# A change to a kernel

A Trainium2 kernel in Tile. Each change is traced through the code before it is run; then its result is given, and at the end why.

## The inputs

From the reference program:

~~~python
D_MODEL = 2048
BATCH = 1
SEQ = 256
DEPTH = 1
GRID_W = 64
CTX_LEN = 256
NORM_EPS = 1e-6
RW_HEADS = 16
RW_HEAD_DIM = 64
RW_WIDTH = RW_HEADS * RW_HEAD_DIM
RW_DECAY_RANK = 96
RW_ICLR_RANK = 96
RW_GATE_RANK = 64
RW_GN_EPS = 64e-5
RW_COLS = 3 * RW_WIDTH + 2 * RW_DECAY_RANK + 2 * RW_ICLR_RANK + RW_GATE_RANK
RW_SPLITS = (RW_WIDTH, 2 * RW_WIDTH, 3 * RW_WIDTH, 3 * RW_WIDTH + 2 * RW_DECAY_RANK,
             3 * RW_WIDTH + 2 * RW_DECAY_RANK + 2 * RW_ICLR_RANK)
GDN_HEADS = 8
GDN_HEAD_DIM = 128
GDN_WIDTH = GDN_HEADS * GDN_HEAD_DIM
GDN_CONV = 5
GDN_CHUNK = 64
GDN_CONV_COLS = 3 * GDN_WIDTH
GDN_AB_COLS = 4 * GDN_HEADS
GATE_COLS = 2 * D_MODEL
IN_SPLITS = (RW_COLS, RW_COLS + GDN_CONV_COLS, RW_COLS + GDN_CONV_COLS + GDN_WIDTH,
             RW_COLS + GDN_CONV_COLS + GDN_WIDTH + GDN_AB_COLS)
N_IN = IN_SPLITS[-1] + GATE_COLS
FFN_HIDDEN = -(-8 * D_MODEL // (3 * 256)) * 256
HEAD_DIM = 64
GROUP_HEADS = 8
GROUP_WIDTH = GROUP_HEADS * HEAD_DIM
def setup_inputs(seed=0):
    out = dict(first_inputs(seed))
    for name, value in second_inputs(seed + 1).items():
        if name != "x":
            out[name + "_2"] = value
    return out
def setup_inputs(seed=0):
    import zlib
    import numpy as np
    out = dict(_drawn_inputs(seed))
    spreads = {}
    factors = {'rw_w2': 7.681,
     'rw_k_k': 3.855,
     'rw_k_a': 2.811,
     'rw_ln_w': 4.012,
     'rw_ln_b': 28.598,
     'gdn_norm_w': 3.425,
     'mla_q_norm_2': 3.514,
     'swa_sinks_2': 6.815}
    for name, (base, spread) in spreads.items():
        noise = np.random.default_rng([zlib.crc32(name.encode()), seed]).standard_normal(out[name].shape)
        drawn = base * np.exp(spread * noise) if base else spread * noise
        out[name] = jnp.asarray(drawn.astype(out[name].dtype))
    for name, factor in factors.items():
        out[name] = (out[name] * factor).astype(out[name].dtype)
    return out
~~~

## The kernel

This version passes the check below. Parts that the changes do not touch are left out, as marked.

~~~python
import math
from contextlib import ExitStack
import numpy as np
import concourse.bass as bass
from concourse import mybir
F32 = mybir.dt.float32
F32R = mybir.dt.float32r
AF = mybir.ActivationFunctionType
ALU = mybir.AluOpType
AX = mybir.AxisListType
PSUM = bass.MemoryType.PSUM
DRAM = bass.MemoryType.DRAM
D = 2048
T = 256
EPS = 1e-6
# ... lines 16 to 40 left out
    half = p // 64
# ... lines 42 to 59 left out
    half = p // 64
# ... lines 61 to 67 left out
    same = half[:, None] == half[None, :]
# ... lines 69 to 77 left out
    sm = np.ones((128, 8, 64))
# ... lines 79 to 84 left out
    half = p // 64
    same = half[:, None] == half[None, :]
# ... lines 87 to 102 left out
    oh = (np.arange(32)[:, None] == bucket[None, :]).astype(np.float32)
    c.add("onehot", oh)
    nm = np.zeros((16, 511))
# ... lines 106 to 139 left out
CB = constants_b()
# ... lines 141 to 143 left out
def pack(i):
# ... lines 145 to 220 left out
    of = np.cumsum([0, 384, 128, 32, 512, 512, 512, 8, 512, 128, 128, 128, 128, 128, 128, 24, 512, 128, 128])
# ... lines 222 to 249 left out
    o["wup2"] = blk(g["w_up_2"][0])
    wd2 = g["w_down_2"][0]
    o["wdn2"] = np.ascontiguousarray(np.stack([blk(wd2[:4096]), blk(wd2[4096:])], 0))
    VEC.clear()
    VEC.update(v.pos)
# ... lines 255 to 263 stand in the diff
RINGS = dict(kv=3, r=2, b2=12, b1=3, k2=25, k1=7, s2=2, s1=3, sh=4)
class Body:
    def __init__(self, ctx, tc, a, out, dbg=None):
        self.ctx, self.tc, self.nc, self.a, self.out, self.dbg = ctx, tc, tc.nc, a, out, dbg or {}
        self.nid, self.banks = 0, None
        self.cst = ctx.enter_context(tc.tile_pool(name="cst", bufs=1))
        self.psum(g=3, m=2, s=2, y=1)
        self.dr = ctx.enter_context(tc.tile_pool(name="dr", bufs=1, space=DRAM))
    def psum(self, **banks):
        if self.banks is not None:
            self.banks.close()
        self.banks = self.ctx.enter_context(ExitStack())
        for t, n in banks.items():
            setattr(self, "p" + t, self.banks.enter_context(self.tc.tile_pool(name=self.nm("p" + t), bufs=n, space=PSUM)))
    def nm(self, s):
        self.nid += 1
        return f"{s}_{self.nid}"
# ... lines 281 to 283 left out
    def C(self, name, rows=128):
        if name in C1.pos:
            lo, hi = C1.pos[name]
            return self.c1[:rows, lo:hi]
        lo, hi = CB.pos[name]
        return self.cb[:rows, lo:hi]
    def V(self, name, i=None):
        lo, hi = VEC[name]
        return self.vec[:, lo:hi] if i is None else self.vec[:, lo + i : lo + i + 1]
    def gbank(self):
        return self.pg.tile([128, 512], F32, tag="g", name=self.nm("g"))
    def mbank(self):
        return self.pm.tile([128, 512], F32, tag="m", name=self.nm("m"))
    def sbank(self):
        return self.ps.tile([128, 512], F32, tag="s", name=self.nm("s"))
# ... lines 299 to 303 left out
    def pieces(self, wap, nk):
        kp = self.kp
        for k0 in range(0, nk, kp):
            n = min(kp, nk - k0)
            raw = self.st.tile([128, kp, 128], F32, tag="raw", name=self.nm("raw"), bufs=self.nraw)
            hi = self.st.tile([128, kp, 128], F32R, tag="wh", name=self.nm("wh"), bufs=self.nhi)
            lo = self.st.tile([128, kp, 128], F32R, tag="wl", name=self.nm("wl"), bufs=self.nhi)
# ... lines 311 to 321 left out
        def alloc(self, shape, n="t"):
            return self.bp.tile(shape, F32, tag=tag, name=self.nm(n), bufs=RINGS[tag])
        return alloc
    kv = ring("kv")
# ... lines 326 to 329 left out
    def gemm(self, wap, nk, segs, kofs=0, start=True, stop=True):
        for _ in self.gemm_steps(wap, nk, segs, kofs, start, stop):
            pass
    def fill(self, n):
        for _ in range(n):
            next(self.filler, None)
    def gemm_steps(self, wap, nk, segs, kofs=0, start=True, stop=True):
        mm = self.nc.tensor.matmul
        for k0, n, hi, lo in self.pieces(wap, nk):
            for k in range(n):
                for out, xh, xl, fb in segs:
# ... lines 341 to 345 left out
                    mm(out, hi[:, k, :], xl[:, kk, :], start=False, stop=sp, skip_group_check=True)
            yield
    def setup(self):
        nc, a = self.nc, self.a
        self.vec = self.cst.tile([128, a["vec"].shape[1]], F32, name="vec")
        self.c1 = self.cst.tile([128, a["c1"].shape[1]], F32, name="c1")
        nc.sync.dma_start(self.vec, a["vec"])
        cs = self.cst.tile([128, 32], F32, name="cs")
        th = self.cst.tile([128, 32], F32, name="cth")
        lo, _ = VEC["c"]
        cv = self.vec[:, lo : lo + 32]
        nc.scalar.activation(th, cv, AF.Tanh, scale=0.5)
# ... lines 358 to 370 stand in the diff
        self.coef = self.cst.tile([128, 7, n], F32, name="coef")
        nc.vector.tensor_scalar(self.coef[:, 0], mu, -1.0, 1.0, op0=ALU.mult, op1=ALU.add)
        for q, nme in enumerate(("c0", "c1", "c2", "c3", "even", "odd")):
            nc.vector.tensor_scalar_mul(self.coef[:, 1 + q], mu, self.C(nme))
        vh = self.cst.tile([128, 32], F32, name="vh")
        lo, _ = VEC["w0"]
        nc.vector.tensor_scalar_mul(vh, self.vec[:, lo : lo + 32], -1.0)
        self.w0n, self.a0n = vh[:, 0:16], vh[:, 16:32]
        ka = self.cst.tile([128, 3, 8], F32, name="ka")
        nc.vector.tensor_copy(ka[:, 0], self.V("k_a"))
# ... lines 381 to 388 stand in the diff
            for ss in range(2):
                w = self.a["wada1"][2 * j + ss]
                pt = self.sbank()
# ... lines 392 to 404 stand in the diff
                for q in range(4):
                    mm(pc[:, 2 * q : 2 * q + 2], row[:, q * 128 : q * 128 + 128], self.C("sel", 4),
                       start=q == 0, stop=q == 3, skip_group_check=True)
                lo_, _ = VEC["b_ada"]
                b0 = lo_ + (16 if ss == 0 else 0) + 4 * j
                dst = self.mod1[:, ss, 4 * j : 4 * j + 4, :]
                nc.vector.tensor_tensor(
                    dst, pc[:, 0:8].rearrange("p (q u) -> p q u", u=2),
                    self.vec[:, b0 : b0 + 4].unsqueeze(2).to_broadcast([128, 4, 2]), op=ALU.add)
                if ss == 0:
# ... lines 415 to 421 stand in the diff
            acc = self.cst.tile([128, 512], F32, tag="acc", name=self.nm("acc"), bufs=1)
            k = 0
            while k < 16:
                n = min(self.kp // 4, 16 - k)
                raw = self.st.tile([128, self.kp, 128], F32, tag="raw", name=self.nm("ada"), bufs=self.nraw)
                raw = raw[:, 0 : 4 * n].rearrange("p (n a) b -> p n (a b)", n=n)
                nc.sync.dma_start(raw, self.a["wada2"][q, :, k : k + n, :])
                for u in range(n):
                    sc = self.silc[:, k : k + 1]
                    if k == 0:
                        nc.vector.tensor_scalar_mul(acc, raw[:, u], sc)
# ... lines 433 to 436 left out
                if k == 16:
                    pc = self.mbank()
                    for u in range(4):
                        mm(pc[:, u : u + 1], acc[:, u * 128 : u * 128 + 128], self.C("one"), start=u == 0, stop=u == 3,
                           skip_group_check=True)
# ... lines 442 to 457 left out
    def rsqrt(self, pool, out, src, scale, eps, extra=0.0):
        self.nc.scalar.activation(out, src, AF.Ln, bias=eps, scale=scale)
        self.nc.scalar.activation(out, out, AF.Exp, bias=extra, scale=-0.5)
    def logistic(self, out, src, bias=0.0):
        act = self.nc.scalar.activation
        act(out, src, AF.Exp, bias=bias, scale=-1.0)
        act(out, out, AF.Ln, bias=self.C("one"))
        act(out, out, AF.Exp, scale=-1.0)
    def phase_a(self):
# ... lines 467 to 497 stand in the diff
        co = lambda r: self.coef[:, r, ci : ci + 1]
        n = T if lat_only else 2 * T
        nc.scalar.activation(xs[:, :n], p[:, :n], AF.Copy, scale=co(0))
        xg = xs[:, 0:T].rearrange("p (r w) -> p r w", w=64)
        pg = p[:, 0:T].rearrange("p (r w) -> p r w", w=64)
        def add(o, i, r):
            nc.vector.scalar_tensor_tensor(o, i, co(r), o, op0=ALU.mult, op1=ALU.add)
# ... lines 505 to 511 left out
    def tri_inverse(self, nt, TT):
        nc, mm = self.nc, self.nc.tensor.matmul
# ... lines 514 to 524 left out
        nc.vector.transpose(
            nl.rearrange("p a (m u) -> p a m u", u=2),
            nb.rearrange("p m x -> p x m").unsqueeze(3).to_broadcast([128, 32, 16, 2]))
        tl = self.b2([128, 32, 16], "tl")
        tmp = self.b2([128, 32, 16], "tlt")
        u = self.C("unit")
        nc.vector.tensor_copy(tl, bass.AP(u.tensor, u.offset + 30, [u.ap[0], [1, 32], [-2, 16]]))
        for j in range(31):
            n, r = j // 2 + 1, 31 - j
            nc.vector.tensor_mul(
# ... lines 535 to 542 stand in the diff
        pp = self.sbank().rearrange("p (m c) -> p m c", c=32)
        for m in range(16):
            d, c = divmod(m, 8)
            for h in range(2):
                q0, q1 = slice(64 * h, 64 * h + 32), slice(64 * h + 32, 64 * h + 64)
                n = nt(d, h)
                if d == 0:
                    mm(pp[q1, m, :], n[q0, c, 32:64], v2[q0, m, :], start=True, stop=True, skip_group_check=True)
                else:
                    mm(pp[q0, m, :], n[q1, c, 0:32], v1[q1, m, :], start=True, stop=True, skip_group_check=True)
# ... lines 553 to 576 left out
        for i, pt in enumerate(low):
# ... lines 578 to 592 left out
        nc, mm = self.nc, self.nc.tensor.matmul
# ... lines 594 to 602 left out
        pt = self.mbank()
# ... lines 604 to 606 left out
    def rwkv_prep(self, s):
        nc, mm, C = self.nc, self.nc.tensor.matmul, self.C
# ... lines 609 to 622 left out
        pt = self.mbank().rearrange("p (c v) -> p c v", v=64)
# ... lines 624 to 630 left out
        sq = self.b2([128, 512], "sq")
        nc.scalar.activation(sq, k, AF.Square, scale=self.V("k_k", s))
        pt = self.mbank()
# ... lines 634 to 642 left out
        def direction(d):
            tw = self.rwkv_low(s, d, lw, gate)
            yield
            cs = self.b2([128, 512], "cs")
# ... lines 647 to 677 left out
            for h in range(2):
                i = slice(64 * h, 64 * h + 64)
                pt = self.mbank().rearrange("p (g c t) -> p g c t", g=2, c=4)
                for c in range(4):
                    mm(pt[:, :, c, :], bk[i, c, h : h + 2, :], krd[i, c, :, :], start=c == 0, stop=c == 3,
                       skip_group_check=True)
                nc.vector.tensor_mul(gk[h][:, 0:4, :], pt[:, 0], ms.to_broadcast([128, 4, 64]))
                nc.vector.tensor_mul(gr[:, h], pt[:, 1], mi.to_broadcast([128, 4, 64]))
            for h in range(2):
                i = slice(64 * h, 64 * h + 64)
                pt = self.mbank()[:, 0:256].rearrange("p (c t) -> p c t", c=4)
                for c in range(4):
                    mm(pt[:, c, :], bk[i, 4 + c, h : h + 2, :], kcd[i, c, :], start=c == 0, stop=c == 3,
                       skip_group_check=True)
# ... lines 692 to 695 left out
            for h in range(2):
                i, n = slice(64 * h, 64 * h + 64), slice(64 - 64 * h, 128 - 64 * h)
                for c in range(8):
                    mm(pt[i, self.step(c, d), :], gk[h][n, c, :], stk[h][n, c, :], start=True, stop=True,
                       skip_group_check=True)
# ... lines 701 to 703 left out
            for h in range(2):
                i = slice(64 * h, 64 * h + 64)
                pt = self.mbank().rearrange("p (c t) -> p c t", t=64)
# ... lines 707 to 714 left out
                nc.gpsimd.tensor_add(kds, kds, u[:, 0:T])
                nc.vector.tensor_copy(ec[:, :, 1:2], ext[:, ::-1, 0:1])
# ... lines 717 to 724 stand in the diff
        pt = self.sbank()
        mm(pt[:, 0:T], C("bo"), r, start=True, stop=True)
# ... lines 727 to 733 left out
    def rwkv_scan(self, t):
        nc, mm, C = self.nc, self.nc.tensor.matmul, self.C
# ... lines 736 to 739 left out
        for st in range(8):
# ... lines 741 to 743 left out
            lo_c, up = min(cc), cc[0] < cc[1]
# ... lines 745 to 791 left out
        pt = self.sbank()
        mm(pt[:, 0:T], C("bo"), y, start=True, stop=True)
        nc.vector.scalar_tensor_tensor(y, pt[:, 0:T], -1.0 / 64, y, op0=ALU.mult, op1=ALU.add)
        sq = self.s1([128, T], "ysq")
        nc.scalar.activation(sq, y, AF.Square)
        pt = self.sbank()
# ... lines 798 to 804 left out
    def gdn_gates(self, x):
        nc, mm, C, gp = self.nc, self.nc.tensor.matmul, self.C, self.xf
# ... lines 807 to 832 left out
        for nme, dst in (("tri", self.gc), ("tail", tail)):
            pt = self.mbank()[:, 0:64].rearrange("p (b c) -> p b c", c=16)
            for d in range(2):
                m = C("tri%d" % d) if nme == "tri" else G(f"tail{d}")
                mm(pt[:, :, 8 * d : 8 * d + 8], m, self.g[:, :, 8 * d : 8 * d + 8], start=d == 0, stop=d == 1,
                   skip_group_check=True)
# ... lines 839 to 844 left out
        pt = self.mbank()[:, 0:128].rearrange("p (h b c) -> p h b c", h=2, c=16)
# ... lines 846 to 863 left out
        nc, mm, C = self.nc, self.nc.tensor.matmul, self.C
# ... lines 865 to 967 left out
    def gdn_scan(self, t):
        nc, mm, C = self.nc, self.nc.tensor.matmul, self.C
# ... lines 970 to 974 left out
        for st in range(8):
# ... lines 976 to 981 left out
            if S is not None:
                x = self.s1([128, 2, 128], "x0")
                px = self.sbank()[:, 0:256].rearrange("p (h v) -> p h v", h=2)
                for hp in range(2):
                    for d in range(2):
                        r = slice(64 * pf[d], 64 * pf[d] + 64)
                        mm(px[r, hp, :], t["kn"][hp][:, cc[d] * 64 : cc[d] * 64 + 64], S[:, hp, d, :], start=True, stop=True,
                           skip_group_check=True)
# ... lines 990 to 1006 left out
            if lat:
                vb = self.s1([128, 2, 128], "vb")
                for hp in range(2):
                    nc.scalar.activation(vb[:, hp], pu[:, hp], AF.Copy,
                                         scale=self.sc[:, 1, w_, bl, 2 * g + hp : 2 * g + hp + 1])
            if st < 7:
                S2 = self.s2([128, 2, 2, 128], "S")
                for d in range(2):
# ... lines 1015 to 1020 left out
                    else:
                        for hp in range(2):
                            col = 8 * d + 2 * g + hp
# ... lines 1024 to 1034 left out
        sq = self.s2([128, 512], "osq")
        nc.scalar.activation(sq, O, AF.Square)
        pt = self.sbank()
        mm(pt, C("ones"), sq, start=True, stop=True)
        self.rsqrt(None, sq, pt, 1.0 / 128, C("eps"))
        y = self.s2([128, 512], "o")
        nc.vector.scalar_tensor_tensor(y, O, self.V("gnw"), sq, op0=ALU.mult, op1=ALU.mult)
# ... lines 1042 to 1044 left out
    def gate_cols(self):
        for j in range(16):
            pt = self.gbank()
            for i in range(2):
                yield from self.gemm_steps(self.a["wigt"][j, i], 16, [(pt[:, i * T : i * T + T], *self.xl, i == 0)])
# ... lines 1050 to 1055 stand in the diff
            nc.vector.tensor_add(out, y, x)
        else:
            nc.vector.scalar_tensor_tensor(out, y, scale, x, op0=ALU.mult, op1=ALU.add)
        for a, w in ((acc, 1.0), (acc2, self.V("final_norm_w", j))):
            if a is None:
                continue
            sq = self.sm.tile([128, T], F32, tag="sq", name=self.nm("sq"), bufs=2)
            nc.scalar.activation(sq, out, AF.Square, scale=w)
            if j == 0:
                nc.vector.tensor_copy(a, sq)
            else:
                nc.vector.tensor_add(a, a, sq)
    def sqrt_ready(self, acc):
        t = self.sm.tile([128, 1], F32, tag="one", name=self.nm("one"), bufs=1)
        self.nc.scalar.activation(t, acc[:, 0:1], AF.Sqrt)
# ... lines 1071 to 1077 stand in the diff
            nc.tensor.matmul(p2[:, 0:T], self.C("ones"), acc2, start=True, stop=True)
            r1 = self.sm.tile([128, T], F32, tag="rstd1", name=self.nm("r1"), bufs=1)
            nc.scalar.activation(r1, pt[:, 0:T], AF.Identity, bias=self.C("deps"), scale=EPS)
            nc.vector.tensor_add(r1, p2[:, 0:T], r1)
            nc.scalar.activation(r, r1, AF.Sqrt, scale=1.0 / D)
            nc.vector.reciprocal(r, r)
            last = nc.scalar.activation(r1, pt[:, 0:T], AF.Sqrt, bias=self.C("eps"), scale=1.0 / D)
            with self.tc.issue_after(last.ins):
                nc.scalar.preload_act_table_set("natural_log_exp_and_others")
            nc.vector.reciprocal(r1, r1)
            return r, r1
# ... lines 1089 to 1109 stand in the diff
        ol = om.tile([128, 16, T], F32R, name="ol")
        for k in range(0, 16, 2):
            raw = self.kv([128, 2, T], "oraw")
            nc.gpsimd.dma_start(raw, self.oab[:, k : k + 2])
            nc.scalar.activation(oh[:, k : k + 2], raw, AF.Copy)
            nc.vector.tensor_sub(ol[:, k : k + 2], raw, oh[:, k : k + 2])
        return oh, ol
    def merge(self, oh, ol, mm_):
# ... lines 1118 to 1120 left out
        for j in range(16):
            gt = self.sm.tile([128, 2, T], F32, tag="gt", name=self.nm("gt"), bufs=2)
            nc.gpsimd.dma_start(gt, self.gts[:, j])
            pt = self.gbank()
            self.gemm(self.a["wm"][j][:, 0:8], 8, [(pt[:, 0:T], oh, ol, True)])
            self.gemm(self.a["wm"][j][:, 8:16], 8, [(pt[:, T:], oh, ol, False)], kofs=8)
            nc.vector.tensor_mul(gt, gt, pt.rearrange("p (i t) -> p i t", i=2))
            m = self.sm.tile([128, T], F32, tag="hn", name=self.nm("m"), bufs=3)
            nc.vector.tensor_add(m, gt[:, 0], gt[:, 1])
# ... lines 1130 to 1144 stand in the diff
                nc.vector.tensor_mul(t, t, pt[:, T:])
                nc.scalar.activation(ah[:, f, :], t, AF.Copy)
                nc.vector.tensor_sub(al[:, f, :], t, ah[:, f, :])
            self.ada_to(256)
            for j in range(16):
                pt = self.gbank()
                if half and j == 12:
# ... lines 1152 to 1165 stand in the diff
                nc.scalar.activation(ah[:, f, :], t, AF.Copy)
                nc.vector.tensor_sub(al[:, f, :], t, ah[:, f, :])
            for j in range(16):
                pt = self.gbank()
# ... lines 1170 to 1186 stand in the diff
    def col(self, i, rows=128):
# ... lines 1188 to 1196 stand in the diff
        for b in range(2):
            self.nc.tensor.transpose(pt[:, b, :], src[:, 128 * b : 128 * b + 128], self.C("ident"))
        self.nc.scalar.activation(dst, pt, AF.Copy)
    def attn_head(self, ob, h, qT, kT, v, scale, bias, rs, sink=None, fq=None, fk=None):
        nc, mm, ap = self.nc, self.nc.tensor.matmul, self.ap
        ps = self.mbank()
        e = fk is None
        mm(ps[:, 0:128], qT[:, 0:128], kT[:, 0:128], start=True, stop=e, skip_group_check=True)
        mm(ps[:, 128:384], qT[:, 128:256], kT, start=False, stop=e, skip_group_check=True)
        if fk is not None:
            sel, fc = fk
            mm(ps[:, 0:128], sel, fc[:, 0:128], start=False, stop=True, skip_group_check=True)
# ... lines 1209 to 1237 left out
    def o_half(self):
        self.oT = [self.ot.tile([128, 8, T], F32R, tag=f"oT{i}", name=self.nm("oT"), bufs=2) for i in range(2)]
# ... lines 1240 to 1254 left out
            f = self.sm.tile([128, T], F32, tag="hn", name=self.nm("gf"), bufs=3)
# ... lines 1256 to 1258 left out
    def normed(self, ob, rs, tag="og"):
        og = self.ap.tile([128, 2, 512], F32, tag=tag, name=self.nm(tag), bufs=1)
        for b in range(2):
            self.nc.vector.tensor_mul(og[:, b].rearrange("p (h v) -> p h v", v=64), ob[b],
                                      rs[:, b].unsqueeze(2).to_broadcast([128, 8, 64]))
        return og
    def sigmoid(self, out, src, scale=1.0):
        nc = self.nc
        nc.vector.tensor_scalar(out, src, -scale, 80.0, op0=ALU.mult, op1=ALU.min)
        nc.scalar.activation(out, out, AF.Exp)
        nc.vector.tensor_scalar(out, out, 1.0, None, op0=ALU.add)
        nc.vector.reciprocal(out, out)
    def mla_in(self):
        nc, mm, ap, C = self.nc, self.nc.tensor.matmul, self.ap, self.C
        def lat_norm(tag, chunks, w, dim):
            x = self.mp.tile([128, len(chunks), T], F32, name=tag)
# ... lines 1275 to 1283 stand in the diff
            for n in range(len(chunks)):
                nc.vector.scalar_tensor_tensor(x[:, n], x[:, n], self.V(w, n), r, op0=ALU.mult, op1=ALU.mult)
# ... lines 1286 to 1292 stand in the diff
        nc.vector.tensor_mul(self.kpe[p, 0], ps[0:32], cos[0:32])
        nc.vector.tensor_mul(self.kpe[p, 1], ps[p], sin[p])
# ... lines 1295 to 1297 left out
        nc.scalar.activation(x[f, 0], ps[f], AF.Identity, bias=self.V("foxb")[f])
        nc.scalar.activation(x[f, 1], x[f, 0], AF.Abs)
        nc.scalar.activation(x[f, 1], x[f, 1], AF.Exp, scale=-1.0)
        nc.scalar.activation(x[f, 1], x[f, 1], AF.Ln, bias=C("one")[f])
        nc.vector.scalar_tensor_tensor(x[f, 0], x[f, 0], 0.0, x[f, 1], op0=ALU.min, op1=ALU.subtract)
# ... lines 1303 to 1315 left out
        nc, mm, ap = self.nc, self.nc.tensor.matmul, self.ap
# ... lines 1317 to 1326 left out
            wq = self.mp.tile([128, 3, 128], F32, tag="wuq", name=self.nm("wuq"), bufs=2)
# ... lines 1328 to 1367 left out
    def kv_group(self, ki, vi, tag):
        k = self.fcopy("k" + tag, self.col(ki))
        vt = self.ap.tile([128, 2, 128], F32, tag="v" + tag, name=self.nm("v" + tag), bufs=1)
        self.tok_major(vt, self.fcopy("vf", self.col(vi), bufs=2))
        return k, vt
    def nsa(self):
        nc, mm, ap, C = self.nc, self.nc.tensor.matmul, self.ap, self.C
        pe = self.np.tile([128, 160], F32, name="cpe")
        nc.sync.dma_start(pe, self.a["cpe"])
        gl = []
# ... lines 1378 to 1384 stand in the diff
                nc.scalar.activation(kc[0:64, g], ps[r], AF.Copy)
                nc.vector.tensor_copy(kc[64:128, g, 0 : T - 1], ps[r, 1:T])
            pc = self.mbank()
            for l in range(16):
                mm(pc[0:64, 0:30].rearrange("p (g c) -> p g c", g=2), w1[:, l, :], kc[:, :, 2 * l : 2 * l + 225 : 16],
                   start=l == 0, stop=l == 15, skip_group_check=True)
            for l in range(16):
                mm(pc[0:64, 30:31], w1[:, l, :], pe[:, 16 * kv + l : 16 * kv + l + 1], start=False, stop=l == 15,
                   skip_group_check=True)
# ... lines 1394 to 1426 left out
        for b in range(2):
            for h in range(8):
                qq, r = hd(h)
                mm(pc[h // 4][:, b, h % 4, 0:15], qq[r, 128 * b : 128 * b + 128], kcm[r, h // 4, :], start=True, stop=True,
                   skip_group_check=True)
        s = self.np.tile([128, 2, 8, 16], F32, name="cs")
# ... lines 1433 to 1447 left out
        og = self.np.tile([128, 2, 512], F32, tag="on", name=self.nm("on"), bufs=1)
        gate = self.tokm[:, :, 8:32].rearrange("p b (h i) -> p b h i", i=3)
        pt = self.mbank()[:, 0:256].rearrange("p (b q) -> p b q", b=2)
# ... lines 1451 to 1469 left out
    def swa(self):
# ... lines 1471 to 1473 left out
        q = [self.fcopy(f"q{i}", self.col(29 + i), 0.125) for i in range(4)]
        ob, rs = self.obanks(), ap.tile([128, 2, 8], F32, tag="rs", name=self.nm("rs"), bufs=2)
        for h in range(8):
            r = slice(64 * (h // 4), 64 * (h // 4) + 64)
            vv = [v[:, b, 64 * (h // 4) : 64 * (h // 4) + 64] for b in range(2)]
# ... lines 1479 to 1491 stand in the diff
        self.oab = self.dr.tile([128, 16, T], F32, name="oab")
        self.gts = self.dr.tile([128, 16, 2, T], F32, name="gts")
        self.low = self.dr.tile([128, 4, 512], F32, name="low")
        self.rel = self.dr.tile([16, 128, 384], F32, name="rel")
        self.filler = self.gate_cols()
        self.nfill = 0
        self.ada, self.ada_done, self.ada_rate, self.credit = self.ada2(), 0, 0.0, 0.0
        right = ExitStack()
        st_b = right.enter_context(pool("stb", side="right"))
        self.stream(st_b, 4, NRAW, NHI)
        self.xlat = right.enter_context(pool("xlat", side="right"))
        xcs = ExitStack()
# ... lines 1504 to 1510 stand in the diff
            self.gdn_gates(x0)
# ... lines 1512 to 1515 left out
            for s in range(8):
                self.nfill = FILL[0]
                t = self.rwkv_prep(s)
                self.nfill = 0
# ... lines 1520 to 1530 left out
            oh, ol = self.o_load(om)
        stc = self.ctx.enter_context(pool("stc"))
# ... lines 1533 to 1537 left out
        self.sm = self.ctx.enter_context(pool("sm"))
# ... lines 1539 to 1541 left out
        acc = xp.tile([128, T], F32, name="ssq")
        acc2 = xp.tile([128, T], F32, name="ssq2")
        self.wfa = xp.tile([128, 16], F32, name="wfa")
        nc.vector.tensor_mul(self.wfa, self.V("final_norm_w"), self.V("norm_attn"))
        nc.sync.dma_start(x, a["xT"])
        for j in range(16):
            pt = self.gbank()
            self.gemm(a["wout"][j], 16, [(pt[:, 0:T], mh, ml, True)])
            if j % 4 == 0:
                self.ada_to(4 * j + 16)
            if j == 12:
                self.sqrt_ready(acc)
# ... lines 1554 to 1572 stand in the diff
                self.snk = self.wp.tile([128, 2, 8], F32, name="snk")
                nc.sync.dma_start(self.snk[:, 0], a["sinks"][0].partition_broadcast(128))
# ... lines 1575 to 1579 left out
                for k in range(16):
                    nc.vector.scalar_tensor_tensor(x[:, k, :], x[:, k, :], self.V("final_norm_w", k), r1, op0=ALU.mult, op1=ALU.mult)
                self.fox()
                oT = self.oT
                self.tap("oT0", self.oT[0])
                self.o_half()
                with pool("np") as self.np:
# ... lines 1587 to 1600 stand in the diff
            if k % 4 == 3:
                nc.sync.dma_start(self.out[:, k - 3 : k + 1, :], x[:, k - 3 : k + 1, :])
def kernel(**inputs):
# ... lines 1604 to 1608 left out
    aps = {n: nc.dram_tensor(f"in_{n}", v.shape, F32, kind="ExternalInput").ap() for n, v in arrays.items()}
    out = nc.dram_tensor("out_0_dram", (128, 16, T), F32, kind="ExternalOutput").ap()
    with _tile.TileContext(nc) as tc:
        with ExitStack() as ctx:
# ... lines 1613 to 1616 left out
~~~

## The check

Each version is built for the chip and then run in the instruction-level simulator with its race detector on. The run must end, and the outputs must be finite and agree with the reference within bounds. A version can fail by a data race, a semaphore race, a deadlock, NaN or inf, wrong values, a read of memory that it has not written, or a refusal by the build. The simulator fills memory that was never written with NaN and refuses most reads of bytes that still belong to an earlier tile. Tile gives a tile its slot at its first write; tiles of one tag take their slots in the order in which the code first writes them, while other ready work may be reordered; a deadlock over slots is found when the kernel is built. The race detector takes semaphore waits and drains, with what follows from them, as order. Queue order serves between TensorE's matmuls and transposes, except in the row-tile case below; on another engine it does not order a compute instruction's write after an earlier compute instruction's read, whatever the distance. It also counts as data races, when nothing orders them, two engines on one PSUM bank and 32-partition quadrant, reads included; two matmuls from different row tiles of one tiling mode into one bank and quadrant; and two Pool instructions in which different Q7 cores both read or both write the same 16 partitions, the cores being counted from each operand's start partition. A wait on an engine's compute instruction covers its earlier compute instructions. Most reads of SBUF or PSUM bytes last written under another tensor's name are refused, padding included.

## Change 1, to the kernel above

~~~diff
--- before.py
+++ after.py
@@ -255,9 +255,11 @@
     return o
 VEC = {}
 ORDER = [0, 0, 1, 0, 1, 0, 1, 0, 0, 1, 1, 1]
-FILL = (1, (0,) * 8)
+FILL = (0, (0,) * 8)
+FORD = (0, 0, 1, 1, 1, 1, 1, 1, 1, 1, 0, 0)
 ADA = (0.3, 0.35, 0.6, 0.4, 0.52, 0.38)
 ARING = (8, 4, 3)
+AFULL = (2, 5)
 PS1, PS2, PS3 = None, dict(g=3, m=3, s=2), None
 NRAW, NHI = 4, 3
 CRAW, CHI = 4, 3
@@ -358,13 +360,18 @@
         nc.vector.scalar_tensor_tensor(cs, th, 1.0, cv, op0=ALU.add, op1=ALU.mult)
         nc.vector.tensor_scalar_mul(cs, cs, 0.5)
         self.silc = cs
+        self.silk = cs.rearrange("p (u k) -> p k u", u=2)
         self.cst4 = self.cst.tile([128, 16, 4], F32R, name="cst4")
         csv = cs.rearrange("p (u k) -> p k u", u=2)
         nc.scalar.activation(self.cst4[:, :, 0:2], csv, AF.Copy)
         nc.vector.tensor_sub(self.cst4[:, :, 2:4], csv, self.cst4[:, :, 0:2])
         nc.sync.dma_start(self.c1, a["c1"])
         self.cb = self.xlat.tile([128, a["cb"].shape[1]], F32, name="cb")
-        nc.sync.dma_start(self.cb, a["cb"])
+        self.mod1 = self.cst.tile([128, 2, 16, 2], F32, name="mod1")
+        self.mod2 = self.cst.tile([128, 64], F32, name="mod2")
+    def shift_coefs(self):
+        nc = self.nc
+        nc.sync.dma_start(self.cb, self.a["cb"])
         n = 28
         lo, _ = VEC["mu_k"]
         mu = self.vec[:, lo : lo + n]
@@ -381,8 +388,6 @@
         nc.vector.tensor_scalar(ka[:, 1], self.V("k_a"), -1.0, 1.0, op0=ALU.mult, op1=ALU.add)
         nc.vector.tensor_scalar_mul(ka[:, 2], self.V("r_k"), 0.5)
         self.ka = ka
-        self.mod1 = self.cst.tile([128, 2, 16, 2], F32, name="mod1")
-        self.mod2 = self.cst.tile([128, 64], F32, name="mod2")
     def ada1(self):
         nc, mm = self.nc, self.nc.tensor.matmul
         for j in range(4):
@@ -392,13 +397,20 @@
                 for k0 in range(0, 16, 2):
                     raw = self.tmp.tile([128, 2, 512], F32, tag="araw", name=self.nm("araw"), bufs=ARING[0])
                     nc.sync.dma_start(raw, w[:, k0 : k0 + 2, :])
+                    if k0 // 2 in AFULL:
+                        for k in range(2):
+                            mm(pt[:2, :], self.silk[:, k0 + k, :], raw[:, k, :], start=False, stop=False,
+                               skip_group_check=True)
+                        continue
                     hi = self.tmp.tile([128, 2, 512], F32R, tag="awh", name=self.nm("awh"), bufs=ARING[1])
                     lo = self.tmp.tile([128, 2, 512], F32R, tag="awl", name=self.nm("awl"), bufs=ARING[2])
                     nc.scalar.activation(hi, raw, AF.Copy)
                     nc.vector.tensor_sub(lo, raw, hi)
                     for k in range(2):
-                        mm(pt[:4, :], self.cst4[:, k0 + k, :], hi[:, k, :], start=k0 + k == 0, stop=False)
-                        mm(pt[:4, :], self.cst4[:, k0 + k, :], lo[:, k, :], start=False, stop=k0 + k == 15)
+                        mm(pt[:4, :], self.cst4[:, k0 + k, :], hi[:, k, :], start=k0 + k == 0, stop=False,
+                           skip_group_check=True)
+                        mm(pt[:4, :], self.cst4[:, k0 + k, :], lo[:, k, :], start=False, stop=k0 + k == 15,
+                           skip_group_check=True)
                 row = self.tmp.tile([4, 512], F32, tag="row", name=self.nm("row"), bufs=2)
                 nc.scalar.activation(row, pt[:4, :], AF.Copy)
                 pc = self.mbank()
@@ -415,7 +427,7 @@
                     lo_, _ = VEC["norm1_w"]
                     nw = self.vec[:, lo_ + 4 * j : lo_ + 4 * j + 4].unsqueeze(2).to_broadcast([128, 4, 2])
                     nc.vector.scalar_tensor_tensor(dst, dst, 1.0, nw, op0=ALU.add, op1=ALU.mult)
-            yield j
+                yield
     def ada2(self):
         nc, mm = self.nc, self.nc.tensor.matmul
         for q in range(16):
@@ -467,31 +479,37 @@
         nc, mm = self.nc, self.nc.tensor.matmul
         self.xl = [self.xlat.tile([128, 16, T], F32R, name=f"xlat{i}") for i in range(2)]
         self.xc = [self.xctx.tile([128, 16, T], F32R, name=f"xctx{i}") for i in range(2)]
+        ada = self.ada1()
+        next(ada)
         raw = [self.tmp.tile([128, 16, T], F32, name=f"xin{i}") for i in range(2)]
-        for r, n in zip(raw, ("xT", "ctxT")):
-            nc.sync.dma_start(r, self.a[n])
         pt = self.mbank()
         for k in range(16):
             sq = self.tmp.tile([128, 512], F32, tag="sq", name=self.nm("sq"), bufs=2)
-            for i in range(2):
+            for i, n in enumerate(("xT", "ctxT")):
+                if k % 4 == 0:
+                    nc.sync.dma_start(raw[i][:, k : k + 4], self.a[n][:, k : k + 4])
                 nc.scalar.activation(sq[:, i * T : i * T + T], raw[i][:, k, :], AF.Square)
             mm(pt, self.C("ones"), sq, start=k == 0, stop=k == 15)
         rstd = self.tmp.tile([128, 512], F32, name="rstd1")
         self.rsqrt(None, rstd, pt, 1.0 / D, self.C("eps"))
         low = [self.gbank() for _ in range(3)] + [self.py.tile([128, 512], F32, tag="y", name=self.nm("g"))]
-        for j in self.ada1():
+        for j in range(4):
+            next(ada)
+            if j == 3:
+                self.shift_coefs()
             for k in range(4 * j, 4 * j + 4):
                 for i, (xh, xl) in enumerate((self.xl, self.xc)):
                     t = self.tmp.tile([128, T], F32, tag="hn", name=self.nm("hn"), bufs=3)
-                    nc.vector.tensor_mul(t, raw[i][:, k, :], rstd[:, i * T : i * T + T])
-                    nc.scalar.activation(t, t, AF.Identity, bias=self.mod1[:, 1, k, i : i + 1],
-                                         scale=self.mod1[:, 0, k, i : i + 1])
-                    nc.scalar.activation(xh[:, k, :], t, AF.Copy)
-                    nc.vector.tensor_sub(xl[:, k, :], t, xh[:, k, :])
+                    b = self.mod1[:, 1, k, i : i + 1]
+                    nc.vector.scalar_tensor_tensor(t, raw[i][:, k, :], self.mod1[:, 0, k, i : i + 1],
+                                                   rstd[:, i * T : i * T + T], op0=ALU.mult, op1=ALU.mult)
+                    nc.scalar.activation(xh[:, k, :], t, AF.Identity, bias=b)
+                    nc.vector.scalar_tensor_tensor(xl[:, k, :], t, b, xh[:, k, :], op0=ALU.add, op1=ALU.subtract)
             for i, pt in enumerate(low):
                 self.gemm(self.a["wi0"][i][:, 4 * j : 4 * j + 4], 4,
                           [(pt[:, 0:T], *self.xl, True), (pt[:, T:], *self.xc, False)], kofs=4 * j,
                           start=j == 0, stop=j == 3)
+            next(ada, None)
         return low
     def shift_mix(self, xs, p, ci, lat_only=False):
         nc = self.nc
@@ -535,8 +553,8 @@
                 tmp[:, :r, :n], nl[:, j + 1 :, j : j + 1].to_broadcast([128, r, n]),
                 tl[:, j : j + 1, :n].to_broadcast([128, r, n]))
             nc.vector.tensor_add(tl[:, j + 1 :, :n], tl[:, j + 1 :, :n], tmp[:, :r, :n])
-            if self.nfill and j % 4 == 3:
-                self.fill(self.nfill)
+            if self.nfill and j % self.nfill == self.nfill - 1:
+                self.fill(1)
         v1, v2 = nb, tmp.rearrange("p a c -> p (a c)").rearrange("p (m c) -> p m c", c=32)
         nc.vector.transpose(v2.rearrange("p m (c u) -> p c m u", u=2), tl.rearrange("p a c -> p c a"))
         nc.vector.transpose(v1, v2)
@@ -717,8 +735,9 @@
             t["kr"][d], t["kc"][d], t["GR"][d], t["bkT"][d] = krd, kcd, gr, bt
             yield
         D = [direction(d) for d in range(2)]
-        for d in ORDER:
+        for d, n in zip(ORDER, FORD):
             next(D[d])
+            self.fill(n)
         t["TT"] = TT = [self.k2([128, 8, 64], "TT") for _ in range(2)]
         self.tri_inverse(lambda d, h: GK[d][h], TT)
         nc.vector.scalar_tensor_tensor(r, r, self.ka[:, 2, s : s + 1], kds, op0=ALU.mult, op1=ALU.mult)
@@ -1050,6 +1069,12 @@
             t = self.b2([128, 2, T], "gt")
             self.logistic(t, pt.rearrange("p (i t) -> p i t", i=2))
             self.nc.gpsimd.dma_start(self.gts[:, j], t)
+    def split(self, hl, k, x, w):
+        nc = self.nc
+        nc.scalar.activation(hl[0][:, k, :], x, AF.Copy, scale=w)
+        nc.vector.scalar_tensor_tensor(hl[1][:, k, :], x, w, hl[0][:, k, :], op0=ALU.mult, op1=ALU.subtract)
+    def hl(self, name):
+        return [self.hlp.tile([128, 16, T], F32R, tag=f"hl{i}", name=self.nm(name)) for i in range(2)]
     def resid(self, y, j, scale, x, out, acc, acc2=None):
         nc = self.nc
         if scale is None:
@@ -1071,7 +1096,7 @@
     def rms(self, acc, acc2=None):
         nc = self.nc
         pt = self.mbank()
-        r = self.sm.tile([128, T], F32, tag="rstd", name=self.nm("rstd"), bufs=1)
+        r = self.sm.tile([128, T], F32, tag="rstd" if acc2 is None else "ur", name=self.nm("rstd"), bufs=1)
         nc.tensor.matmul(pt[:, 0:T], self.C("ones"), acc, start=True, stop=True)
         if acc2 is not None:
             p2 = self.mbank()
@@ -1089,21 +1114,14 @@
         nc.scalar.activation(r, pt[:, 0:T], AF.Sqrt, bias=self.C("eps"), scale=1.0 / D)
         nc.vector.reciprocal(r, r)
         return r
-    def norm(self, pool, x, r, w, shift=None, name="h"):
+    def norm(self, hl, x, r, w, shift):
         nc = self.nc
-        hi = pool.tile([128, 16, T], F32R, name=self.nm(name + "h"))
-        lo = pool.tile([128, 16, T], F32R, name=self.nm(name + "l"))
         for k in range(16):
             t = self.sm.tile([128, T], F32, tag="hn", name=self.nm("hn"), bufs=3)
             nc.vector.scalar_tensor_tensor(t, x[:, k, :], w[:, k : k + 1], r, op0=ALU.mult, op1=ALU.mult)
-            if shift is None:
-                nc.scalar.activation(hi[:, k, :], t, AF.Copy)
-                nc.vector.tensor_sub(lo[:, k, :], t, hi[:, k, :])
-            else:
-                b = shift[:, k : k + 1]
-                nc.scalar.activation(hi[:, k, :], t, AF.Identity, bias=b)
-                nc.vector.scalar_tensor_tensor(lo[:, k, :], t, b, hi[:, k, :], op0=ALU.add, op1=ALU.subtract)
-        return hi, lo
+            b = shift[:, k : k + 1]
+            nc.scalar.activation(hl[0][:, k, :], t, AF.Identity, bias=b)
+            nc.vector.scalar_tensor_tensor(hl[1][:, k, :], t, b, hl[0][:, k, :], op0=ALU.add, op1=ALU.subtract)
     def o_load(self, om):
         nc = self.nc
         oh = om.tile([128, 16, T], F32R, name="oh")
@@ -1130,15 +1148,18 @@
             nc.scalar.activation(mh[:, j, :], m, AF.Copy)
             nc.vector.tensor_sub(ml[:, j, :], m, mh[:, j, :])
         return mh, ml
-    def ffn1(self, hh, hl, x, fp, acc, acc2):
+    def ffn1(self, h, x, fp, acc, acc2):
         nc = self.nc
+        u = None
         for half in range(2):
+            if half:
+                self.rel_rows(fp)
             ah = fp.tile([128, 22, T], F32R, tag="ah", name=self.nm("ah"), bufs=1)
             al = fp.tile([128, 22, T], F32R, tag="al", name=self.nm("al"), bufs=1)
             for f in range(22):
                 pt = self.gbank()
                 for i in range(2):
-                    self.gemm(self.a["wgu"][22 * half + f, i], 16, [(pt[:, i * T : i * T + T], hh, hl, i == 0)])
+                    self.gemm(self.a["wgu"][22 * half + f, i], 16, [(pt[:, i * T : i * T + T], *h, i == 0)])
                 t = self.sm.tile([128, T], F32, tag="hn", name=self.nm("si"), bufs=3)
                 nc.scalar.activation(t, pt[:, 0:T], AF.Tanh, scale=0.5)
                 nc.vector.scalar_tensor_tensor(t, t, 1.0, pt[:, 0:T], op0=ALU.add, op1=ALU.mult)
@@ -1152,14 +1173,18 @@
                     self.sqrt_ready(acc)
                 self.gemm(self.a["wdn"][half, j], 22, [(pt[:, 0:T], ah, al, True)])
                 self.resid(pt[:, 0:T], j, self.mod2[:, 48 + j : 49 + j], x[:, j, :], x[:, j, :], *((acc, acc2) if half else (None,)))
-    def ffn2(self, hh, hl, x, fp, acc):
+                if half:
+                    u = u or self.hl("u")
+                    self.split(u, j, x[:, j, :], self.wfa[:, j : j + 1])
+        return u
+    def ffn2(self, h, x, fp, acc, r2):
         nc = self.nc
         for half in range(2):
             ah = fp.tile([128, 32, T], F32R, tag="ah", name=self.nm("ah"), bufs=1)
             al = fp.tile([128, 32, T], F32R, tag="al", name=self.nm("al"), bufs=1)
             for f in range(32):
                 pt = self.gbank()
-                self.gemm(self.a["wup2"][32 * half + f], 16, [(pt[:, 0:T], hh, hl, True)])
+                self.gemm(self.a["wup2"][32 * half + f], 16, [(pt[:, 0:T], *h, True)])
                 t = self.sm.tile([128, T], F32, tag="hn", name=self.nm("si"), bufs=3)
                 nc.scalar.activation(t, pt[:, 0:T], AF.Relu)
                 nc.vector.tensor_mul(t, t, t)
@@ -1170,17 +1195,19 @@
                 if half and j == 12:
                     self.sqrt_ready(acc)
                 self.gemm(self.a["wdn2"][half, j], 32, [(pt[:, 0:T], ah, al, True)])
-                self.resid(pt[:, 0:T], j, None, x[:, j, :], x[:, j, :], acc if half else None)
+                t = self.sm.tile([128, T], F32, tag="hn", name=self.nm("y"), bufs=3)
+                nc.vector.tensor_mul(t, pt[:, 0:T], r2)
+                self.resid(t, j, None, x[:, j, :], x[:, j, :], acc if half else None)
     def rel_rows(self, pool):
         nc = self.nc
-        c2 = pool.tile([128, 1022], F32, name="c2r")
+        oh, e = (pool.tile([128, 512], F32, name=n) for n in ("onehot", "relrow"))
         lo, _ = C2.pos["onehot"]
-        nc.sync.dma_start(c2, self.a["c2"][:, lo : lo + 1022])
+        nc.sync.dma_start(oh[0:32, 0:511], self.a["c2"][0:32, lo : lo + 511])
+        nc.sync.dma_start(e[0:16, 0:511], self.a["c2"][0:16, lo + 511 : lo + 1022])
         pt = self.mbank()
-        nc.tensor.matmul(pt[:16, 0:511], self.V("relb")[0:32], c2[0:32, 0:511], start=True, stop=True)
-        e = pool.tile([16, 511], F32, name="relrow")
-        nc.vector.tensor_add(e, pt[:16, 0:511], c2[0:16, 511:1022])
-        nc.gpsimd.dma_start(self.rel, e[:, 0:384].unsqueeze(1).to_broadcast([16, 128, 384]))
+        nc.tensor.matmul(pt[:16, 0:511], self.V("relb")[0:32], oh[0:32, 0:511], start=True, stop=True)
+        nc.vector.tensor_add(e[0:16, 0:511], pt[:16, 0:511], e[0:16, 0:511])
+        nc.gpsimd.dma_start(self.rel, e[0:16, 0:384].unsqueeze(1).to_broadcast([16, 128, 384]))
     def D2(self, name, rows=slice(0, 128)):
         lo, hi = C2.pos[name]
         return self.c2[rows, lo - 1022 : hi - 1022]
@@ -1188,9 +1215,9 @@
         pt = self.gbank()
         self.gemm(self.a["wi2"][i], 16, [(pt[:, 0:T], *self.u, True)])
         return pt[:, 0:T]
-    def fcopy(self, tag, ps, scale=1.0, shape=None, bufs=1):
+    def fcopy(self, tag, ps, scale=1.0, bufs=1):
         t = self.ap.tile([128, T], F32, tag=tag, name=self.nm(tag), bufs=bufs)
-        self.nc.scalar.activation(t, ps, AF.Copy, scale=scale)
+        self.nc.vector.scalar_tensor_tensor(t, ps, scale, self.ur, op0=ALU.mult, op1=ALU.mult)
         return t
     def tok_major(self, dst, src):
         pt = self.mbank()[:, 0:256].rearrange("p (b f) -> p b f", b=2)
@@ -1275,9 +1302,9 @@
             pt = self.mbank()
             for n, i in enumerate(chunks):
                 ps = self.col(i)
-                nc.vector.tensor_copy(x[:, n], ps)
+                nc.vector.tensor_mul(x[:, n], ps, self.ur)
                 sq = self.sm.tile([128, T], F32, tag="sq", name=self.nm("sq"), bufs=2)
-                nc.scalar.activation(sq, ps, AF.Square)
+                nc.scalar.activation(sq, x[:, n], AF.Square)
                 mm(pt[:, 0:T], C("ones"), sq, start=n == 0, stop=n == len(chunks) - 1)
             r = self.sm.tile([128, T], F32, tag="rstd", name=self.nm("rstd"), bufs=1)
             self.rsqrt(None, r, pt[:, 0:T], 1.0 / dim, C("eps"))
@@ -1286,7 +1313,7 @@
             return x
         self.ckv = lat_norm("ckv", [0], "kvn", 128)
         self.cq = lat_norm("cq", [1, 2, 3], "qn", 384)
-        ps = self.col(4)
+        ps = self.fcopy("vf", self.col(4), bufs=2)
         cos, sin = self.D2("cos"), self.D2("sin")
         self.kpe = self.mp.tile([128, 2, T], F32, name="kpe")
         p = slice(64, 96)
@@ -1378,7 +1405,7 @@
         for kv in range(2):
             w1 = self.np.tile([128, 16, 64], F32, tag="cw1", name=self.nm("cw1"), bufs=1)
             nc.sync.dma_start(w1, self.a["cw1"][:, kv * 1024 : kv * 1024 + 1024].rearrange("p (l e) -> p l e", l=16))
-            ps = self.col(5 + kv)
+            ps = self.fcopy("vf", self.col(5 + kv), bufs=2)
             kc = self.np.tile([128, 2, T], F32, tag="kc2", name=self.nm("kc2"), bufs=1)
             for g in range(2):
                 r = slice(64 * g, 64 * g + 64)
@@ -1479,13 +1506,13 @@
             self.attn_head(ob, h, q[h % 4][r], k[r], vv, 1.0, rb[:, h], rs,
                            sink=(self.snk[:, 0, h : h + 1], self.snk[:, 1, h : h + 1]))
         self.group_out(3, self.normed(ob, rs))
-    def proj2(self, half, oT, x, acc):
+    def proj2(self, half, oT, x, acc=None, h=None):
         for j in range(16):
             pt = self.gbank()
-            if half and j == 8:
-                self.sqrt_ready(acc)
             self.gemm(self.a["wout2"][half, j], 8, [(pt[:, 0:T], *oT, True)])
             self.resid(pt[:, 0:T], j, None, x[:, j, :], x[:, j, :], acc)
+            if h is not None:
+                self.split(h, j, x[:, j, :], self.V("norm_mlp", j))
     def run(self):
         nc, tc, a = self.nc, self.tc, self.a
         pool = lambda name, bufs=1, side=None: tc.tile_pool(name=name, bufs=bufs, side=side)
@@ -1504,7 +1531,6 @@
         self.xctx = xcs.enter_context(pool("xctx", side="right"))
         self.setup()
         with pool("tmp") as self.tmp:
-            self.rel_rows(self.tmp)
             low = self.phase_a()
         with pool("xf") as self.xf, pool("bp") as self.bp:
             x0 = self.rwkv_lora(low)
@@ -1554,19 +1580,20 @@
             self.resid(pt[:, 0:T], j, self.mod2[:, j : j + 1], x[:, j, :], x[:, j, :], acc)
         right.close()
         self.tap("x1", x)
+        self.hlp = self.ctx.enter_context(pool("hl"))
         with pool("f1") as fp:
             self.ada_to(192)
             self.ada_rate = ADA[5]
-            hh, hl = self.norm(fp, x, self.rms(acc), self.mod2[:, 32:48], self.mod2[:, 16:32])
+            h = self.hl("h")
+            self.norm(h, x, self.rms(acc), self.mod2[:, 32:48], self.mod2[:, 16:32])
             if PS1:
                 self.psum(**PS1)
-            self.ffn1(hh, hl, x, fp, acc, acc2)
+            self.u = self.ffn1(h, x, fp, acc, acc2)
         self.tap("x2", x)
-        with pool("up") as up, pool("oT") as self.ot:
+        with pool("oT") as self.ot:
             if PS2:
                 self.psum(**PS2)
-            r, r1 = self.rms(acc, acc2)
-            self.u = self.norm(up, x, r, self.wfa, name="u")
+            self.ur, r1 = self.rms(acc, acc2)
             with pool("wp") as self.wp, pool("ap") as self.ap:
                 self.c2 = self.wp.tile([128, a["c2"].shape[1] - 1022], F32, name="c2")
                 nc.sync.dma_start(self.c2, a["c2"][:, 1022:])
@@ -1587,14 +1614,19 @@
                     self.nsa()
                     self.swa()
             self.tap("oT1", self.oT[0])
-            self.proj2(0, oT, x, None)
-            self.proj2(1, self.oT, x, acc)
+            self.proj2(0, oT, x)
+            h = self.hl("v")
+            self.proj2(1, self.oT, x, acc, h)
         self.tap("x3", x)
         with pool("f2") as fp:
-            hh, hl = self.norm(fp, x, self.rms(acc), self.V("norm_mlp"), name="v")
             if PS3:
                 self.psum(**PS3)
-            self.ffn2(hh, hl, x, fp, acc)
+            pt = self.mbank()
+            nc.tensor.matmul(pt[:, 0:T], self.C("ones"), acc, start=True, stop=True)
+            r2 = self.sm.tile([128, T], F32, tag="rstd1", name="r2", bufs=1)
+            nc.vector.tensor_scalar(r2, pt[:, 0:T], 1.0 / D, EPS, op0=ALU.mult, op1=ALU.add)
+            nc.vector.reciprocal(r2, r2)
+            self.ffn2(h, x, fp, acc, r2)
         r = self.rms(acc)
         for k in range(16):
             nc.vector.scalar_tensor_tensor(x[:, k, :], x[:, k, :], self.V("final2", k), r, op0=ALU.mult, op1=ALU.mult)
~~~

### Trace

1. Hunks in order.
- Constants: `FILL` becomes `(0, ...)`; new `FORD` and `AFULL`.
- `setup`: new view `silk`; the `cb` load and the coefficients move to `shift_coefs`; `mod1`/`mod2` are allocated earlier.
- `ada1`: chunks 2 and 5 are multiplied as fp32 into `pt[:2]`; one yield per `ss`.
- `phase_a`: generator order, chunked `raw` loads, fused normalisation.
- `tri_inverse` and `rwkv_prep`: fill points; these touch g banks and ring `b2`.
- `split`, `hl`: pool `hl`, tags `hl0`/`hl1`, 16 KiB each.
- `rms`: tag `ur` when `acc2` is given. `norm` writes given tiles.
- `ffn1`: calls `rel_rows`, builds `u`. `ffn2`: multiplies by `r2`.
- `rel_rows`: two [128,512] tiles in `f1`.
- `fcopy`, `lat_norm`, `col(4)`, `col(5+kv)`: multiply by `ur`.
- `proj2`, `run`: wiring for `h`, `u`, `r2`.

2. Fill constants. With `self.nfill = FILL[0]` = 0, `if self.nfill and j % self.nfill == ...` stops at its first operand, so there is no modulo by zero. `ORDER` and `FORD` both have 12 entries, so `zip` drops no direction step.

3. Fill pressure. The sum of `FORD` is 8. If `kp` is 4, as `self.stream(st_b, 4, NRAW, NHI)` suggests, one j of `gate_cols` is 2 × 4 = 8 yields. At s=0, eight steps finish all matmuls of j=0; the ninth, at s=1 position 2, evacuates the bank through `t = self.b2([128, 2, T], "gt")` and starts j=1. At s=7, j=7 is likewise still unevacuated at the end. Does a g bank held across the next `rwkv_prep` starve it? The previous code made 7 fills per s (j=3,7,...,27), so a bank was already open at most boundaries; three g banks exist. The new fact is one `gt` in ring `b2` (12 slots) between direction steps. A deadlock needs all twelve slots held by live tiles; the counts in the direction body are left out, so this remains open with no printed evidence of failure.

4. `ada1` accumulation. Per `ss`, k0 runs 0,2,...,14. At k0=0 `start=k0 + k == 0` clears the bits and writes rows 0–3 over 512 columns. At k0=4 and 10 the chunk index is 2 and 5: `mm(pt[:2, :], self.silk[:, k0 + k, :], raw[:, k, :], start=False, ...)`. At k0=14, k=1 the stop is set. Do rows 2–3 lack something? Rows 0–1 carry the high part of silu(c) and rows 2–3 the remainder, added by `sel`. The full fp32 value in rows 0–1 already contains the remainder, so the sum is right. The Trainium skill's page on PSUM says a matmul without `first_mm` adds where the bit is set; k0=0 set every column in quadrant 0. All operands start at partition 0, so there is one row tile. `silk` views `cs`, fp32 [128,16,2] with step 16; `raw` is fp32, N=512. fp32 operands are legal.

5. Generator order. `next(ada)` runs (0,0). At j=0 `next(ada)` runs (0,1), and the trailing call runs (1,0). At j=3 the first call runs (3,1), the last returns None. Blocks 4j..4j+3 of both `mod1` halves therefore exist when read. `mod1` is allocated in `setup` before this.

6. Constants before `cb`. `cb` is filled only at j=3. Reads before that are `ones`, `eps`, `sel`. Are they in `c1`? `C` checks `C1.pos` first; those tables are left out. `c1` is still loaded in `setup`. `shift_coefs` itself issues the load before reading `c0`..`odd`, and `coef`, `w0n`, `ka` are used only by later phases in the printed code. A misplaced name among the three would be a read before write; nothing printed shows one.

7. `raw` and normalisation. DMAs at k=0,4,8,12 cover all 16 rows of both inputs before their Square. Then t = raw·scale·rstd, xh = round(t+b), xl = (t+b)−xh: the same algebra as before. All operands start at partition 0. This closes on `op0=ALU.add, op1=ALU.subtract`.

8. Pool `hl`. `h` holds slots `hl0`/`hl1` through the `wgu` matmuls. In half 1 the f loop finishes before j=0 creates `u`, whose first write is in `split`. That write waits on earlier `h` matmuls only, and they do not need `u`. `hl("v")` is created after `swa`; the printed readers of `u`, in `split` and inside `col` calls, all come before it. The last two generations therefore form no cycle either.

9. `rel_rows`. `oh[0:32, 0:511]` is loaded and exactly that is read; `e[0:16, 0:511]` is loaded, and the add reads one PSUM and one SBUF input. The unwritten tail is not touched. Are the two tiles one slot? They have separate names, as `xin0`/`xin1` have; even with one slot, the second load would wait only for the matmul that reads the first. The DRAM write of `self.rel` now comes in `ffn1`, before `swa`. No earlier reader is printed.

10. Attention scaling. u = x·wfa is linear, so `col` gives W·u and the token factor may follow it. `ur` comes from a ones matmul, equal on all partitions, indexed by token along the free dimension as in `col`'s [128,T] output. `lat_norm` multiplies before squaring. `col(4)` and `col(5+kv)` now pass through `fcopy("vf", ..., bufs=2)`, the same tag and count as `kv_group`. `x` is overwritten by `r1` only after `u` was split.

11. Lifetime of `ur`. Would `lat_norm`'s `rstd` tile reuse it? `tag="rstd" if acc2 is None else "ur"` keeps it apart. The `rms` branch with `acc2` computes it before `pool("ap")` opens.

12. Operand legality after the move to SBUF. `tensor_mul(self.kpe[p, 0], ps[0:32], cos[0:32])` now has two SBUF inputs, both in quadrant 0; the second has both at 64. The Trainium skill's VectorE page warns of inputs in different quadrants; these match. Other users of `fcopy` in left-out lines cannot be examined: one fed with something other than `col` would get a wrong `ur`. `tok_major` needs an SBUF source, which suits `fcopy(col)`.

13. `ffn2`. relu(r·z)² = r²·relu(z)² since r > 0, and r2 = 1/(sum/D + EPS) = r². `h` is x·norm_mlp from `proj2(1)`, after both halves' residual. `acc` is complete at j=15 and is overwritten only in half 1 of `ffn2`, after the ones matmul read it. `r2` uses tag `rstd1`; `r1` is dead by then, and the final `rms(acc)` uses `rstd`, so `r2` survives. `resid` then adds two SBUF tiles from partition 0.

14. Space. `hl` replaces 32 KiB formerly in `f1`, `up` and `f2`. Growth is 1 KiB in `sm` (`ur`) and 4 KiB in `f1`. With pool `hl`, `f1` comes to 44 + 32 + 4 = 80 KiB against `f2`'s 64 + 32 = 96 KiB, so `f1` is not the larger of the two. The total cannot be formed from the printed lines.

15. Removed waits. The dropped `sqrt_ready` in `proj2` only touched a table with a scratch tile; the result was not consumed. No ordering went with it.

16. Weighing. No printed line yields a certain fault. Open points, in order met: the homes of `ones`/`eps`/`sel`, the `b2` ring with `gt` inside the directions, and unseen `fcopy`/`col` users. The riskiest new access is the fp32 accumulate into `pt[:2]`, closed by `start=k0 + k == 0` at k0=0; next is the reuse of `hl0`/`hl1`, closed by the finished f loop. The forecast is that the version passes.

Verdict before the run: it passes the check (chance of passing: 80 in 100).

### Result

The version passed the check.

## Why change 1 passed

A near version deadlocked:

~~~text
DeadlockException: Deadlock detected!
Tile wuq_4492_29569 (needed by I-29570, InstDMACopy from kernel.py::1355) is waiting for a slot of tag 'wuq' of pool 'mp' (bufs=2); all of that tag's slots are held by wuq_4472_29497, wuq_4482_29533.
Tile rstd_4428_29186 (needed by I-29187, InstActivation from kernel.py::471) is waiting for a slot of tag 'rstd' of pool 'sm' (bufs=1); all of that tag's slots are held by rstd_4416_29093.
Tile vf_4653_30542 (needed by I-30543, InstTensorScalarPtr from kernel.py::1220) is waiting for a slot of tag 'vf' of pool 'ap' (bufs=2); all of that tag's slots are held by vf_4635_30408, vf_4644_30475.
[cut]
~~~

From that version to this one:

~~~diff
--- before.py
+++ after.py
@@ -1097,5 +1097,5 @@
         nc = self.nc
         pt = self.mbank()
-        r = self.sm.tile([128, T], F32, tag="rstd", name=self.nm("rstd"), bufs=1)
+        r = self.sm.tile([128, T], F32, tag="rstd" if acc2 is None else "ur", name=self.nm("rstd"), bufs=1)
         nc.tensor.matmul(pt[:, 0:T], self.C("ones"), acc, start=True, stop=True)
         if acc2 is not None:
~~~

One place that breaks easily is the root tile that `rms` returns as `self.ur`. `fcopy` and `lat_norm` multiply by it after every printed `col`, so it stays live from before `mla_in` to the last such read in `swa`. `lat_norm` also asks for `tag="rstd"` with `bufs=1`. The line `tag="rstd" if acc2 is None else "ur"` gives the long-lived tile its own slot.

The near version differs only there. Its message says `rstd_4428_29186`, needed by an `InstActivation`, waits while `rstd_4416_29093` holds the slot. The holder is likely the `rms` tile and the waiter the first `lat_norm` tile, written by the `Ln` in `rsqrt`.

The holder cannot be released until the later `fcopy` reads have run. `vf_4653_30542` waits behind two `vf` tiles, and `wuq` tiles are held too, likely because their consumers need the latents that `lat_norm` makes. That closes the cycle. The message names the three waits, while the links between them are inferred.

The deciding rule, from the message and the check's text, is that tiles of one tag share `bufs` slots and a slot is reused only after all reads of its holder. Before the change the root was consumed by `norm` ahead of `mla_in`, so the shared tag was harmless.

On a chip. No chip run of this version is shown, and a pass in the simulator leaves that open.

The trace in hindsight. The forecast was right. Step 11 decided it: it asked whether `lat_norm`'s `rstd` tile would reuse `ur`'s slot and closed on the tag line. It did not name the deadlock that a shared tag would bring, and step 16 ranked other accesses as riskier. Step 16 also lists its open points out of the order in which they were met, since the `b2` ring came in step 3, before step 6, and leaves out the space total of step 14.

The recounts hold: 12 entries each in `ORDER` and `FORD`, 8 fills per pass against 7, chunks 2 and 5, and, with pool `hl`, 80 KiB against 96 KiB.

The pass settles, for the simulator, the open doubts of step 3 (the `b2` ring), step 6 (the homes of `ones`, `eps`, `sel`), step 12 (unseen `fcopy` users) and step 14 (space). Steps 3, 4, 6 and 12 rested partly on left-out lines, such as `kp` and the contents of `sel`.

To carry over. When a change makes a formerly short-lived tile a value read throughout a later phase, look for every other request of its tag inside that phase and compare it with `bufs`. A single slot asked for again before the last read deadlocks if that read depends on the new tile.
